# A change to a kernel

A Trainium2 kernel in raw Bass. Each change is traced through the code before it is run; then its result is given, and at the end why.

## The inputs

From the reference program:

~~~python
D_MODEL = 1024
BATCH = 1
SEQ = 512
DEPTH = 1
HEAD_DIM = 64
MIX_WIDTH = D_MODEL
A_WIDTH = D_MODEL // 4
A_HEADS = A_WIDTH // HEAD_DIM
A_DK = HEAD_DIM
A_DV = HEAD_DIM
B_WIDTH = D_MODEL // 2
B_BLOCKS = B_WIDTH // HEAD_DIM
B_CONV = 4
LRU_C = 8.0
C_WIDTH = MIX_WIDTH - A_WIDTH - B_WIDTH
C_HEADS = C_WIDTH // HEAD_DIM
C_DV = HEAD_DIM
C_DK = C_DV // 2
C_GATE_RANK = 16
C_GATE_NORM = 16.0
CHUNK = 64
D_FF = 2688
FFN_CONV = 3
EPS = 1e-6
F_FLOOR = 1e-20
IN_SIZES = (A_HEADS * A_DK, A_HEADS * A_DK, A_HEADS * A_DV, A_HEADS * A_DV,
            B_WIDTH, B_WIDTH,
            C_HEADS * C_DK, C_HEADS * C_DK, C_WIDTH, C_WIDTH, C_GATE_RANK)
IN_SPLITS = tuple(int(s) for s in np.cumsum(IN_SIZES)[:-1])
IN_COLS = int(sum(IN_SIZES))
DEPTH_2 = 2
Q_BLOCK = 128
N_MIXERS = 2
DIFF_HEADS = 8
DIFF_HEAD_DIM = D_MODEL // (2 * DIFF_HEADS)
SB_HEADS = 16
SB_HEAD_DIM = D_MODEL // SB_HEADS
N_GROUPS = 4
EXPERTS_PER_GROUP = 8
N_EXPERTS = N_GROUPS * EXPERTS_PER_GROUP
def setup_inputs(seed=0):
    out = dict(first_inputs(seed))
    for name, value in second_inputs(seed + 1).items():
        if name != "x":
            out[name + "_2"] = value
    return out
def setup_inputs(seed=0):
    import zlib
    import numpy as np
    out = dict(_drawn_inputs(seed))
    spreads = {}
    factors = {'rg_b_a': 4.77,
     'rg_b_x': 3.14,
     'gla_b_gate': 3.288,
     'gla_norm': 2.746,
     'norm1_g_2': 4.777,
     'norm2_g_2': 3.682,
     'diff_lambda_q2_2': 4.326,
     'diff_lambda_k2_2': 8.0,
     'diff_subln_g_2': 6.368,
     'router_group_b_2': 6.657,
     'router_expert_b_2': 7.187,
     'final_norm_g_2': 2.954}
    for name, (base, spread) in spreads.items():
        noise = np.random.default_rng([zlib.crc32(name.encode()), seed]).standard_normal(out[name].shape)
        drawn = base * np.exp(spread * noise) if base else spread * noise
        out[name] = jnp.asarray(drawn.astype(out[name].dtype))
    for name, factor in factors.items():
        out[name] = (out[name] * factor).astype(out[name].dtype)
    return out
~~~

## The kernel

This version passes the check below. Parts that the changes do not touch are left out, as marked.

~~~python
from contextlib import ExitStack, contextmanager
import concourse.bass as bass
from concourse import mybir
ALU = mybir.AluOpType
ACT = mybir.ActivationFunctionType
AX_X = mybir.AxisListType.X
F32 = mybir.dt.float32
I32 = mybir.dt.int32
U8 = mybir.dt.uint8
P = 128
T = 512
TT = T // P
D = 1024
KD = D // P
EPS = 1e-6
SUBLN_EPS = 1e-5
HEAD = 64
# ... lines 18 to 31 left out
GROUPS, PER_GROUP = 4, 8
E = GROUPS * PER_GROUP
HID = 512
KH = HID // P
BLOCK = 64
# ... lines 37 to 47 left out
class Chain:
    def __init__(self, eng, sem):
        self.eng, self.sem, self.n = eng, sem, 0
# ... lines 51 to 54 left out
    def after(self, n):
        self.eng.wait_ge(self.sem, n)
# ... lines 57 to 65 left out
class Stream:
    def __init__(self, kit, landed, count):
        self.kit, self.landed, self.pieces, self.count, self.at = kit, landed, [], list(count), []
        self.slots, self.slot, self.before, self.held = list(range(RING)), [], [], {}
    def rotate(self, *slots):
        self.slots = list(slots)
# ... lines 72 to 85 left out
    def view(self, n, chunks=KD, cols=512):
# ... lines 87 to 89 left out
    def wait(self, eng, n):
        eng.wait_ge(self.landed[self.slot[n]], self.at[n])
    def load(self, sp, n):
        before = self.before[n]
        if before:
            sp.wait_ge(self.kit.used[before.group][before.used], before.used_at)
        for dst, src in self.pieces[n].loads:
            sp.dma_start(dst, src).then_inc(self.landed[self.slot[n]], 16)
class Norm:
    def __init__(self, k, sems, counts, i, xn, apart):
        self.sems, self.counts, self.i, self.xn = sems, counts, i, xn
        self.banks = lambda tt: (k.ps[:, tt, :], k.ps[:, TT + tt, :]) if apart else (k.ps[:, 2 * tt, :], k.ps[:, 2 * tt + 1, :])
        self.ss, self.vr, self.rt, self.rstd = k.ss, k.vr, k.rt, k.rstd
    def after(self, eng, name, n):
        eng.wait_ge(self.sems[name], self.i * self.counts[name] + n)
NORM_COUNTS = {"sq": TT, "var": TT, "root": TT, "rstd_set": TT, "xn": TT, "turned": TT, "hT_act": TT, "hT_dve": TT}
ROW_NORM_COUNTS = {"sq": TT, "var": TT, "root": TT, "rstd_set": TT, "normed": TT}
def squares_scalar(act, k, s, tt, x_ready):
    x_ready(act, tt)
    col = slice(tt, tt + 1)
    act.activation(s.xn[:, tt, :], k.x[:, tt, :], ACT.Square, accum_out=s.ss[:, col]).then_inc(s.sems["sq"], 1)
    s.after(act, "var", tt + 1)
    act.activation(s.rt[:, col], s.vr[:, col], ACT.Sqrt).then_inc(s.sems["root"], 1)
def var_vector(dve, s, tt):
    col = slice(tt, tt + 1)
    s.after(dve, "sq", tt + 1)
    dve.tensor_scalar(s.vr[:, col], s.ss[:, col], 1.0 / D, EPS, ALU.mult, ALU.add).then_inc(s.sems["var"], 1)
def root_vector(dve, s, tt):
    col = slice(tt, tt + 1)
    s.after(dve, "root", tt + 1)
    dve.reciprocal(s.rstd[:, col], s.rt[:, col]).then_inc(s.sems["rstd_set"], 1)
    s.after(dve, "rstd_set", tt + 1)
# ... lines 122 to 124 left out
def scaled_vector(dve, k, s, tt):
    rstd_vector(dve, s, tt)
    dve.tensor_scalar(s.xn[:, tt, :], k.x[:, tt, :], s.rstd[:, tt:tt + 1], None, ALU.mult).then_inc(s.sems["xn"], 1)
def turn_tensor(pe, k, s, tt):
# ... lines 129 to 131 left out
        mm = pe.transpose(bank[:, c % 4 * P:(c % 4 + 1) * P], s.xn[:, tt, c::KD], k.ident[:, :])
    mm.then_inc(s.sems["turned"], 1)
def turned_scalar(act, k, s, tt):
    s.after(act, "turned", tt + 1)
    for c in range(4, KD):
        ins = act.activation(k.hT[:, c, tt * P:(tt + 1) * P], s.banks(tt)[1][:, (c - 4) * P:(c - 3) * P], ACT.Identity,
                             bias=s.shift(c), scale=s.gain(c))
    ins.then_inc(s.sems["hT_act"], 1)
def turned_vector(dve, k, s, tt):
# ... lines 141 to 144 left out
    ins.then_inc(s.sems["hT_dve"], 1)
def hT_ready(eng, s, tiles=TT):
# ... lines 147 to 151 left out
def gained_vector(dve, k, s, tt, gain):
    dve.scalar_tensor_tensor(out=k.x[:, tt, :], in0=k.x[:, tt, :], scalar=s.rstd[:, tt:tt + 1], in1=gain,
                             op0=ALU.mult, op1=ALU.mult).then_inc(s.sems["normed"], 1)
def features(pe, out, w, cols, x, chunks=KD):
    for c in range(chunks):
        mm = pe.matmul(out, w[:, c, cols], x[:, c, :], start=(c == 0), stop=(c == chunks - 1))
    return mm
def tokens(pe, out, x, tt, w, chunks=KD):
    for c in range(chunks):
        mm = pe.matmul(out, x[:, c, tt * P:(tt + 1) * P], w[:, c, :], start=(c == 0), stop=(c == chunks - 1))
# ... lines 162 to 175 left out
def job_order():
# ... lines 177 to 179 left out
    for n, (j, pieces) in enumerate(STEPS):
        gates = step_gates(n)
# ... lines 182 to 215 left out
def preps_for(unit):
    t, kind, i, _ = unit
# ... lines 218 to 238 left out
def first_block_tensor(pe, k):
# ... lines 240 to 308 left out
    def out_pair(tile, pair):
# ... lines 310 to 316 left out
        for c in range(TT):
            head = 2 * t if t < 2 else 2 * pair
            col = c % 2 * 256 + head * HEAD
# ... lines 320 to 348 left out
    for tt in range(TT):
# ... lines 350 to 377 left out
    for n, (j, pieces) in enumerate(STEPS):
        gates = step_gates(n)
# ... lines 380 to 408 left out
    for tt in range(TT):
# ... lines 410 to 412 left out
        for tt in range(TT):
# ... lines 414 to 418 left out
    for tt in range(TT):
# ... lines 420 to 423 left out
def first_block_scalar(act, k):
# ... lines 425 to 469 left out
    def head_norm(ready, m):
# ... lines 471 to 473 left out
        act.activation(k.onorm[:, :, :].rearrange("p t c -> p (t c)"), k.ps[:, 2:4, :].rearrange("p b c -> p (b c)"), ACT.Square).then_inc(s.osq, 1)
        act.wait_ge(s.ovar, m + 1)
        act.activation(k.hrt[:, m, :], k.hvar[:, m, :], ACT.Sqrt).then_inc(s.oroot, 1)
# ... lines 477 to 479 left out
    act.activation(k.sp_e[:, :], k.sp_e[:, :], ACT.Exp, scale=-1.0).then_inc(s.par_act, 1)
# ... lines 481 to 498 left out
    def decay_gate():
# ... lines 500 to 502 left out
        act.activation(k.f2c, k.f2c, ACT.Exp, scale=-1.0).then_inc(s.par_act, 1)
        act.wait_ge(s.par_act, 6)
        act.activation(k.f2c, k.f2c, ACT.Ln, bias=k.one_col, scale=1.0).then_inc(s.ln_ready, 1)
    def decays(tiles):
        act.wait_ge(s.par_pool, 1)
        for t in tiles:
            act.activation(k.th(t), k.ga[:, t, :], ACT.Tanh, scale=k.sp8[:, t:t + 1]).then_inc(s.B_tanh, 1)
            act.wait_ge(s.B_tanh, t + 1)
            act.activation(k.ga[:, t, :], k.ga[:, t, :], ACT.Exp, scale=k.sp8n[:, t:t + 1]).then_inc(s.B_a, 1)
    def roots(tiles):
        for t in tiles:
            act.wait_ge(s.B_square, t + 1)
            act.activation(k.th(t), k.th(t), ACT.Sqrt).then_inc(s.B_sqrt, 1)
    empty(18)
    for n, (j, _) in enumerate(STEPS):
# ... lines 518 to 547 left out
def first_block_vector(dve, k, ch):
# ... lines 549 to 613 left out
    def empty(t, kind, i=0, pair=0):
# ... lines 615 to 624 left out
        elif kind == "state":
# ... lines 626 to 628 left out
            for c in range(TT - 1):
                for h in range(tile.heads):
                    own = slice(h * HEAD, (h + 1) * HEAD)
                    r = tile.rows(h)
                    src = (a[r, c * P + h * HEAD:c * P + (h + 1) * HEAD] if t < 2 else
# ... lines 634 to 720 left out
    def head_sums(m):
        dve.wait_ge(s.osq, m + 1)
        sq = k.onorm[:, :, :].rearrange("p t (h d) -> p (t h) d", d=HEAD)
        ch.link(dve.tensor_reduce(k.hss[:, m, :], sq, AX_X, ALU.add))
        dve.tensor_scalar(k.hvar[:, m, :], k.hss[:, m, :], 1.0 / HEAD, EPS, ALU.mult, ALU.add).then_inc(s.ovar, 1)
    def head_scale(m, v, normed):
        dve.wait_ge(s.oroot, m + 1)
        sq = k.onorm[:, :, :].rearrange("p t (h d) -> p (t h) d", d=HEAD)
# ... lines 729 to 732 left out
        dve.tensor_tensor(k.onorm[:, :, :], k.onorm[:, :, :], v[:, :, 256:512], ALU.mult).then_inc(normed, 1)
# ... lines 734 to 745 left out
    for tt in range(TT):
        dve.wait_ge(s.w_out_done, tt + 1)
        for half in range(2):
# ... lines 749 to 889 left out
def ffn_tensor(pe, k):
# ... lines 891 to 908 left out
    for group in range(GROUPS_FFN):
        base = 4 * (group % 2)
        weights = weights_of(k, group)
# ... lines 912 to 934 left out
    for step in range(DOWN_STEPS):
        group = GROUPS_FFN + step
        half, r, sub = step // 4, step // 2 % 2, step % 2
# ... lines 938 to 943 left out
        weights = weights_of(k, group)
# ... lines 945 to 973 left out
    for half in range(2):
# ... lines 975 to 977 left out
    for tt in range(TT):
# ... lines 979 to 984 left out
def ffn_scalar(act, k):
# ... lines 986 to 1007 left out
    for half in range(2):
# ... lines 1009 to 1011 left out
        act.copy(k.down_part, k.ps[:, 7 * half, :]).then_inc(s.ffn_first_out, 1)
def ffn_vector(dve, k, ch, a):
# ... lines 1014 to 1035 left out
    def convolve(n, g):
        if n >= 2:
            dve.wait_ge(s.ffn_gelu, n - 1)
        out, src = k.conv[:, (n - 1) % 2, :], k.gpad[:, (n - 1) % 2, :]
# ... lines 1040 to 1083 left out
        add = lambda x, y: dve.tensor_tensor(x, x, y, ALU.add)
# ... lines 1085 to 1110 left out
    dve.wait_ge(s.gain_landed, 16)
    for tt in range(TT):
# ... lines 1113 to 1117 left out
        dve.wait_ge(k.row_norm.sems["normed"], tt + 1)
# ... lines 1119 to 1173 left out
        mm = pe.matmul(value_bank(k, v, n)[:, tt * 256:(tt + 1) * 256], x[:, c, tt * P:(tt + 1) * P], w[:, c, :],
                       start=(tt == 0 and c == 0), stop=(c == 3), skip_group_check=True)
    return mm
def values_tensor(pe, k, a, tt, between=None):
# ... lines 1178 to 1187 left out
def values_late_tensor(pe, k, a, v, tiles, before=None, behind=None):
# ... lines 1189 to 1201 left out
        for tt in tiles:
# ... lines 1203 to 1211 left out
def groups_tensor(pe, k, a):
    inputs = activations(k)
    for g in range(len(a.groups)):
# ... lines 1215 to 1220 left out
        weights = {1: w11, 2: w21, 3: w22, 4: t4, 5: t1, 6: t2, 7: w12}
# ... lines 1222 to 1252 left out
def sb_qkv_tensor(pe, k, a, t, cb):
    def third_placed():
        pe.wait_ge(cb.x_ready, TT - 1)
# ... lines 1256 to 1258 left out
    values_tensor(pe, k, a, 0, lambda: pe.wait_ge(cb.x_ready, 2))
# ... lines 1260 to 1263 left out
    values_late_tensor(pe, k, a, 0, (0,), lambda: pe.wait_ge(cb.x_ready, TT), lambda: turn_tensor(pe, k, a.norm, TT - 1))
# ... lines 1265 to 1303 left out
def input_sum(dve, k, a, n, tt):
    low, high, own = slice(0, 4), slice(4, 8), slice(tt * P, (tt + 1) * P)
    first, last = own, slice((tt + 2) * P, (tt + 3) * P)
# ... lines 1307 to 1332 left out
def value_third_vector(dve, k, a, v, ch):
    _, x12, x21, x22 = value_parts(k, v)
# ... lines 1335 to 1395 left out
    for _ in range(n):
# ... lines 1397 to 1399 left out
        c, tt, half = n // 4, n // 2 % 2, n % 2
# ... lines 1401 to 1406 left out
        mm = pe.matmul(k.ps[:, 2 * tt + half, :], k.oT[:, c, tt * P:(tt + 1) * P],
                       a.stream.view(a.first_piece + 6 + half)[:, c, :], start=(c == 0), stop=(c == KD - 1))
# ... lines 1409 to 1412 left out
        for half in range(2):
            a.stream.wait(pe, a.first_piece + 6 + half)
    for tt in range(TT):
# ... lines 1416 to 1432 left out
def out_proj_vector(dve, k, a, m, gate, tmp):
    dve.wait_ge(a.gate_ready, 1)
    for tt in range(TT):
        dve.wait_ge(a.out, tt + 1)
        halves = [t.rearrange("p (h n) -> p h n", h=2) for t in (tmp, gate)]
        dve.tensor_tensor(halves[0], k.ps[:, 2 * tt:2 * tt + 2, :], halves[1], ALU.mult).then_inc(a.gated, 1)
        dve.wait_ge(a.gated, tt + 1)
        dve.tensor_tensor(k.x[:, tt, :], k.x[:, tt, :], tmp, ALU.add).then_inc(a.x_ready, 1)
        dve.wait_ge(a.x_ready, tt + 1)
# ... lines 1442 to 1445 left out
def out_proj_scalar(act, k, a, m):
    def x_ready(eng, tt):
        eng.wait_ge(a.x_ready, tt + 1)
    for tt in range(TT):
# ... lines 1450 to 1459 left out
def diff_tensor(pe, k, a):
# ... lines 1461 to 1469 left out
    def turn(i):
# ... lines 1471 to 1473 left out
        for kt in range(i % TT + 1):
            cols = slice(kt * P, (kt + 1) * P)
# ... lines 1476 to 1488 left out
        for tt in range(TT):
# ... lines 1490 to 1509 left out
def diff_scalar(act, k, a):
    def exps(i):
        h, qt = divmod(i, TT)
        kw = (qt + 1) * P
        if h >= 3 and qt == 0:
            act.wait_ge(a.var, h - 2)
        for m in range(2):
# ... lines 1517 to 1519 left out
            act.activation(buf, buf, ACT.Exp, bias=k.nmax[:, i % 4, m:m + 1], scale=-1.0, accum_out=total).then_inc(a.exped, 1)
# ... lines 1521 to 1526 left out
    def squares(h):
        act.wait_ge(a.valued, TT * h + TT)
        if h:
            act.wait_ge(a.var, h)
        act.activation(k.square, k.ps[:, 6 + h % 2, :], ACT.Square).then_inc(a.squared, 1)
    def head_out(h):
        act.wait_ge(a.head_turned, h + 1)
        act.activation(k.oT[:, h, :], k.ps[:, 6 + h % 2, :], ACT.Copy, scale=k.subln[:, 0:1]).then_inc(a.oT_out, 1)
# ... lines 1535 to 1543 left out
def diff_vector(dve, k, a, ch):
# ... lines 1545 to 1562 left out
    def variance(h):
        total, var, root = k.first_sum[:, h % 3, :], k.head_var, k.head_root
# ... lines 1565 to 1572 left out
        dve.tensor_scalar(root.bitcast(I32), var.bitcast(I32), -0.5, RSQRT_BITS, ALU.mult, ALU.add).then_inc(a.var, 1)
    def normed(h):
        dve.wait_ge(a.rooted, h + 1)
        if h:
            dve.wait_ge(a.head_turned, h)
        dve.tensor_tensor(k.hd.rearrange("p (t d) -> p t d", t=TT), k.ps[:, 6 + h % 2, :].rearrange("p (t d) -> p t d", t=TT),
                          k.head_root.unsqueeze(2).to_broadcast([P, TT, P]), ALU.mult).then_inc(a.head_normed, 1)
# ... lines 1580 to 1589 left out
def diff_gpsimd(pool, k, a):
    def newton(h):
        y, t, steps = k.head_root, k.head_step, 4 * NEWTON * h
        pool.wait_ge(a.var, h + 1)
# ... lines 1594 to 1621 left out
def sb_tensor(pe, k, a):
    def scores(p):
        for c, (c0, _, tiles) in enumerate(SB_CHUNKS):
# ... lines 1625 to 1654 left out
    def values(p):
# ... lines 1656 to 1659 left out
        for kt in range(TT):
            for h in range(2):
                col = (2 * p + h) * HEAD
# ... lines 1663 to 1686 left out
def sb_scalar(act, k, a):
# ... lines 1688 to 1690 left out
    for p in range(SB_PAIRS + 1):
        if p >= 3:
            out(p - 3)
        if p < SB_PAIRS:
# ... lines 1695 to 1700 left out
            act.activation(log, log, ACT.Exp, scale=-1.0).then_inc(a.steps, 1)
            act.wait_ge(a.steps, 2 * p + 2)
            for h in range(2):
                act.activation(log[:, h, :], log[:, h, :], ACT.Ln, bias=k.one_col, scale=1.0).then_inc(a.logged, 1)
# ... lines 1705 to 1754 left out
        sp, carry = k.log[h // 2 % 2][:, h % 2, :], k.carry[:, h % 4, :]
# ... lines 1756 to 1767 left out
        mm = pe.matmul(k.ps[:, 2 * tt, 0:36], k.hT[:, c, tt * P:(tt + 1) * P], k.rw[:, c, :], start=(c == 0), stop=(c == KD - 1))
# ... lines 1769 to 1773 left out
    for src in range(TT):
        mm = pe.matmul(rank[:, src + 1:TT + 1, :], k.ones[:, :], k.sel[:, src:src + 1, :].to_broadcast([P, TT - src, E]),
                       start=(src == 0), stop=(src == TT - 1), skip_group_check=True)
# ... lines 1777 to 1783 left out
        mm = pe.matmul(k.ps[:, 3, 0:2 * PAIRS], k.slot_hot[:, n, :], k.row_hot[:, n, :, :].rearrange("p v g -> p (v g)"),
                       start=(n == 0), stop=(n == 2 * TT - 1))
# ... lines 1786 to 1789 left out
        mm = pe.matmul(k.ps[:, 7, 0:PAIRS], k.slot_hot[:, n, :], k.weight_hot[:, n, :], start=(n == 0), stop=(n == 2 * TT - 1))
    mm.then_inc(m.tabled, 1)
    keep_clock(pe, k, 5, 6)
def router_vector(dve, k, m, ch):
# ... lines 1794 to 1836 left out
    for tt in range(TT):
# ... lines 1838 to 1857 left out
    for half in range(2):
# ... lines 1859 to 1881 left out
    dve.tensor_scalar(k.meta[0:1, 0:1], f("pairs_more")[0:1, 0:1], float(E // 2 - 1), None, ALU.add).then_inc(m.routed, 1)
# ... lines 1883 to 1889 left out
def last_pair(eng, k, m):
    eng.wait_ge(m.routed, 1)
    return eng.value_load(k.meta[0:1, 0:1], min_val=E // 2 - 1, max_val=PAIRS - 1)
def moe_places(k, pair):
    ring = [k.ring[:, slot, :] for slot in range(RING)]
    if pair == 1:
        return k.spare[0:2], [k.spare[2], ring[0]], ring[1:3]
    if pair == 2:
        return ring[3:5], [ring[5], k.spare[0]], k.spare[1:3]
    return ring[0:2], ring[2:4], ring[4:6]
def moe_sync(sp, k, m, a, t):
    def weights(source, dst, expert, landed):
        src = source[bass.ds(expert, 1), :, :].rearrange("a (p k) n -> p (a k n)", p=P)
        sp.dma_start(dst, src).then_inc(landed, 16)
    def half_weights(source, dst, expert, chunks, half, landed):
        n = SLOT_F // 2
        src = source[expert, :, :].rearrange("(p k) n -> p k n", k=chunks)[:, half * chunks // 2:(half + 1) * chunks // 2, :]
        sp.dma_start(dst[:, half * n:(half + 1) * n].rearrange("p (k n) -> p k n", k=chunks // 2), src).then_inc(landed, 16)
# ... lines 1908 to 1927 left out
    sp.wait_ge(a.x_ready, TT)
# ... lines 1929 to 1932 left out
    sp.wait_ge(t.y_stored, 16)
    up(1, 0, m.up1_landed)
    places = moe_places(k, 1)
    for half in range(2):
        if half:
            sp.wait_ge(m.gated, 2)
# ... lines 1939 to 1941 left out
        half_weights(m.w_down, places[2][0], 2, KH, half, m.down1_landed)
    sp.wait_ge(m.upped, 2)
    down(1, 1, m.down1_landed)
    gate(2, 0, m.gate_landed)
    sp.wait_ge(m.downed, 2)
    gate(2, 1, m.gate_landed)
    up(2, 0, m.up_landed)
    sp.wait_ge(m.gated, 3)
    up(2, 1, m.up_landed)
    down(2, 0, m.down_landed)
    sp.wait_ge(m.upped, 3)
    down(2, 1, m.down_landed)
    gate(3, 0, m.gate1_landed)
    sp.wait_ge(m.downed, 3)
    gate(3, 1, m.gate1_landed)
    up(3, 0, m.up1_landed)
    sp.wait_ge(m.gated, 4)
    up(3, 1, m.up1_landed)
    down(3, 0, m.down1_landed)
    sp.wait_ge(m.upped, 4)
    down(3, 1, m.down1_landed)
    def later(i, gate_landed, up_landed, down_landed):
        experts = [sp.value_load(k.meta[0:1, bass.ds(i * 2 + 1 + b, 1)], min_val=0, max_val=E - 1) for b in range(2)]
        gates, ups, downs = moe_places(k, 0)
        sp.wait_ge(m.gated, i + 1)
        for b in range(2):
            weights(m.w_gate, gates[b], experts[b], gate_landed)
        sp.wait_ge(m.upped, i + 1)
        for b in range(2):
            weights(m.w_up, ups[b], experts[b], up_landed)
        sp.wait_ge(m.downed, i + 1)
        for b in range(2):
            weights(m.w_down, downs[b], experts[b], down_landed)
# ... lines 1975 to 1982 stand in the diff
def moe_tensor(pe, k, m, t):
    halves = (slice(0, BLOCK), slice(BLOCK, P))
    def hidden(i, pair, gate_landed, up_landed, first=False):
        places = moe_places(k, pair)
        pe.wait_ge(m.x_landed, i * 16 + 16)
        for c in range(KD):
            mm = pe.transpose(k.ps[:, c // 4, c % 4 * P:(c % 4 + 1) * P], k.xg[:, c::KD], k.ident[:, :])
        mm.then_inc(m.x_turned, 1)
        pe.wait_ge(m.xT_act, i + 1)
        pe.wait_ge(m.xT_dve, i + 1)
        pe.wait_ge(m.hidden, i + 1)
        for kind, (landed, done) in enumerate(((gate_landed, m.gated), (up_landed, m.upped))):
            pe.wait_ge(*landed)
            for c in range(KD):
                for b, slots in enumerate(halves):
                    w = places[kind][b].rearrange("p (k n) -> p k n", k=KD)
                    mm = pe.matmul(k.ps[slots, 2 + kind, :], k.xT[:, c, slots], w[:, c, :],
# ... lines 2000 to 2004 left out
        for c in range(KH):
            mm = pe.transpose(k.ps[:, 4, c * P:(c + 1) * P], k.hid[:, c::KH], k.ident[:, :])
# ... lines 2007 to 2009 left out
    def results(pair, landed):
        pe.wait_ge(*landed)
        for half in range(2):
            mm = down_half(pe, k, moe_places(k, pair)[2], half)
        mm.then_inc(m.downed, 1)
    for opened in (m.x_turned, m.gated, m.upped, m.downed, m.h_turned):
        pe.sem_inc(opened, 1)
    for pair in range(4):
        gate_landed, up_landed, down_landed = ((m.gate_landed, m.up_landed, m.down_landed),
# ... lines 2019 to 2023 left out
    last = last_pair(pe, k, m)
# ... lines 2025 to 2030 left out
        for b, slots in enumerate((slice(0, BLOCK), slice(BLOCK, P))):
# ... lines 2032 to 2035 left out
def moe_scalar(act, k, m):
    def pair(i):
        act.wait_ge(m.x_turned, i + 2)
        act.wait_ge(m.upped, i + 1)
        for c in range(KD // 2):
            ins = act.activation(k.xT[:, c, :], k.ps[:, 0, c * P:(c + 1) * P], ACT.Identity,
                                 bias=m.norm.shift(c), scale=m.norm.gain(c))
        ins.then_inc(m.xT_act, 1)
        act.wait_ge(m.gated, i + 2)
# ... lines 2045 to 2047 left out
        act.copy(k.hTt[:, :, :].rearrange("p c s -> p (c s)"), k.ps[:, 4, :]).then_inc(m.hT_out, 1)
    pair(0)
    pair(1)
    last = last_pair(act, k, m)
# ... lines 2052 to 2054 left out
def moe_vector(dve, k, m, a, t, ch):
    def hidden(i):
        dve.wait_ge(m.x_turned, i + 2)
        dve.wait_ge(m.upped, i + 1)
# ... lines 2059 to 2062 left out
        dve.wait_ge(m.upped, i + 2)
# ... lines 2064 to 2066 left out
    def results(i):
        dve.wait_ge(m.downed, i + 2)
        dve.wait_ge(t.y_stored, i * 16 + 16)
        dve.tensor_tensor(k.ys[:, :], k.ps[:, 5:7, :].rearrange("p b c -> p (b c)"), k.gate_m[:, :], ALU.mult).then_inc(m.y_dve, 1)
# ... lines 2071 to 2077 left out
    last = last_pair(dve, k, m)
    with dve.Fori(0, last - 2) as i:
        hidden(i + 2)
        results(i + 2)
    hidden(last)
    last_slots_vector(dve, k, m, ch, last, t.whole)
def last_slots_vector(dve, k, m, ch, last, whole):
    ch.mark(dve.tensor_copy(k.last_weight, k.slot_weight[:, bass.ds(last, 1)]))
    for tt in range(TT):
        done = ch.mark(dve.tensor_scalar(k.last_token[:, tt:tt + 1], k.slot_token[:, bass.ds(last, 1)], -float(tt * P), None, ALU.add))
    dve.wait_ge(m.hidden, last + 2)
    ch.after(done)
    for tt in range(TT):
        done = ch.mark(dve.tensor_scalar(k.last_hot[:, tt, :], k.count_up, k.last_token[:, tt:tt + 1], k.last_weight,
                                         ALU.is_equal, ALU.mult))
    for n, tt in enumerate(whole):
        for c in range(2):
            weight = k.weights[:, c * TT + tt:c * TT + tt + 1]
            done = ch.mark(dve.tensor_scalar(k.last_diag[:, 2 * n + c, :], k.ident[:, :], weight, None, ALU.mult))
    ch.after(done)
def last_results_tensor(pe, k, t, cb):
    pe.wait_ge(t.down_landed, 32)
# ... lines 2100 to 2105 stand in the diff
        pe.wait_ge(t.loaded[tt], 16)
    for half in range(2):
        cols = slice(half * 512, (half + 1) * 512)
        out = k.ps[:, bank + half, :]
        mm = pe.matmul(out, k.last_hot[:, tt, :], k.ys[:, cols], start=True, stop=not whole)
        for c in range(2 * whole):
            mm = pe.matmul(out, k.last_diag[:, 2 * t.whole.index(tt) + c, :], k.yg[:, 2 * tt + c, cols], start=False, stop=(c == 1))
    mm.then_inc(cb.placed, 1)
def combine_vector(dve, k, t, cb, tt, choices=(0, 1)):
    dve.wait_ge(t.loaded[tt], 16)
    for c in choices:
        dve.scalar_tensor_tensor(out=k.x[:, tt, :], in0=k.yg[:, 2 * tt + c, :], scalar=k.weights[:, c * TT + tt:c * TT + tt + 1],
                                 in1=k.x[:, tt, :], op0=ALU.mult, op1=ALU.add).then_inc(cb.combined, 1)
        dve.wait_ge(cb.combined, 2 * tt + c + 1)
def last_results_vector(dve, k, cb, half):
    dve.wait_ge(cb.halves, half + 1)
    cols = slice(half * 512, (half + 1) * 512)
    dve.tensor_tensor(k.ys[:, cols], k.ps[:, 5 + half, :], k.gate_m[:, cols], ALU.mult).then_inc(cb.ys_set, 1)
def placed_vector(dve, k, cb, tt, bank):
    dve.wait_ge(cb.placed, tt + 1)
    halves = k.x[:, tt, :].rearrange("p (h n) -> p h n", h=2)
    dve.tensor_tensor(halves, k.ps[:, bank:bank + 2, :], halves, ALU.add).then_inc(cb.x_ready, 1)
    dve.wait_ge(cb.x_ready, tt + 1)
def table_constants_gpsimd(pool, k, m):
    it = k.table_i
# ... lines 2131 to 2139 left out
def moe_gpsimd(pool, k, m, t):
    for tt in range(TT):
        m.norm.after(pool, "xn", tt + 1)
        pool.dma_start(k.x_rows[tt * P:(tt + 1) * P, :], k.xn[:, tt, :])\
            .then_inc(m.rows_stored if tt + 1 < TT else t.y_stored, 16)
    pool.memset(k.xg, 0.0).then_inc(m.xg_clear, 1)
def moe_rows_gpsimd(pool, k, w, m, a, t, l):
# ... lines 2147 to 2149 left out
    def scatter():
        rows = bass.IndirectOffsetOnAxis(ap=k.index_y, axis=0)
        pool.indirect_dma_start(t.y_rows, rows, k.ys, None, bounds_check=2 * T - 1, oob_is_err=False).then_inc(t.y_stored, 16)
    pool.wait_ge(m.rows_stored, 16 * (TT - 1))
    pool.wait_ge(t.y_stored, 16)
# ... lines 2155 to 2158 left out
    if l == 1:
        gain = w["final_norm_g"].rearrange("(a d) -> a d", a=1).to_broadcast([P, D])
        pool.dma_start(k.gain_2, gain).then_inc(a.gain_landed, 16)
    pool.wait_ge(a.gate_landed, 32 * 2)
    pool.tensor_tensor(k.gate_m, k.gate_m, k.gate_m_b, ALU.add).then_inc(a.gate_ready, 1)
    last = last_pair(pool, k, m)
    with pool.Fori(0, last) as i:
        pool.wait_ge(m.x_turned, i + 2)
        pool.tensor_copy(k.index_x, k.index[:, bass.ds(i + 1, 1)]).then_inc(m.xg_clear, 1)
# ... lines 2168 to 2172 left out
        pool.tensor_copy(k.index_y, k.index[:, bass.ds(i + PAIRS, 1)]).then_inc(m.y_indexed, 1)
# ... lines 2174 to 2193 left out
    for i, half in enumerate(LEVELS):
# ... lines 2195 to 2203 left out
    it = k.iota_i
# ... lines 2205 to 2210 left out
def parameters_vector(dve, k):
    s = k.s
    dve.wait_ge(s.rows_turned, 1)
    dve.tensor_copy(k.cols[:, :], k.ps[:, 7, 0:PARAMS]).then_inc(s.cols_ready, 1)
# ... lines 2215 to 2224 left out
def lambda_vector(dve, k):
# ... lines 2226 to 2231 left out
    dve.tensor_scalar(k.subln[:, :], k.col("subln", 0), 1.0 - LAMBDA_INIT, None, ALU.mult).then_inc(s.lam_steps, 1)
# ... lines 2233 to 2240 left out
def modulation_gpsimd(pool, k):
# ... lines 2242 to 2250 left out
    for l in range(2):
        for i, v in enumerate((0, 1, 3, 4)):
            pool.dma_start(k.mod[:, l, i, :], k.mod_rows[l, v, :].rearrange("(p k) -> p k", p=P)).then_inc(s.mod_landed, 16)
            pool.dma_start(k.modb[:, l, i, :], k.ada_b[l, v * D:(v + 1) * D].rearrange("(p k) -> p k", p=P)).then_inc(s.mod_landed, 16)
# ... lines 2255 to 2277 left out
def gate_row_loads(pool, k, a, l, v, out, tmp):
    pool.dma_start(out, k.mod_rows[l, v:v + 1, :].to_broadcast([P, D])).then_inc(a.gate_landed, 16)
    pool.dma_start(tmp, k.ada_b[l:l + 1, v * D:(v + 1) * D].to_broadcast([P, D])).then_inc(a.gate_landed, 16)
# ... lines 2281 to 2299 left out
    k.ps = ctx.enter_context(nc.psum_tensor("ps", [P, 8, 512], F32))
# ... lines 2301 to 2310 left out
    k.ident, k.ones, k.before = sb("ident", [P, P]), sb("ones", [P, P]), sb("before", [P, P])
    k.masks = sb("masks", [P, N_LEVELS, P], U8)
    k.cols = sb("cols", [P, PARAMS])
    k.col = lambda name, i: k.cols[:, PARAM_AT[name] + i:PARAM_AT[name] + i + 1]
# ... lines 2315 to 2321 left out
    k.ss, k.vr, k.rt, k.rstd = (sb(n, [P, TT]) for n in ("ss", "vr", "rt", "rstd"))
    k.meta = sb("meta", [1, 2 + MAX_BLOCKS], I32)
    k.xn_first, k.xn, k.xn_late = at(10764, TT, D), at(0, TT, D), at(10752, TT, D)
# ... lines 2325 to 2351 left out
    k.gain_1, k.zero, k.first_product, k.down_part = at(14852, D), at(15876, 512), at(17080, HALF_T), at(11780, T)
# ... lines 2353 to 2387 left out
    k.slot_token, k.slot_weight, k.last_token, k.last_weight = at(keep + 50, PAIRS), at(keep + 74, PAIRS), at(keep + 98, TT), at(keep + 102, 1)
    assert keep + 103 <= 17792
    k.last_hot, k.last_diag = at(10240, TT, P), at(9216, 4, P)
    k.xg, k.xT, k.sg, k.hid, k.hTt, k.ys = (at(8192, D), at(9216, KD, P), at(10240, HID), at(10752, HID), at(11264, KH, P),
                                            at(11776, D))
# ... lines 2393 to 2404 left out
    k.weights = route_at["weights"]
    route_at["w1"], route_at["w2"] = (k.weights[:, c * TT:(c + 1) * TT].rearrange("p (t a) -> p t a", a=1) for c in range(2))
    k.rw, k.rb = at(17792, KD, 36), at(18080, 36)
    k.gate_m, k.gate_m_b = at(off, D), at(off + D, D)
    off += 2 * D
    assert off + D <= 17336, off
    k.gain_2 = at(off, D)
    k.yg = at(0, 2 * TT, D)
def semaphores(nc, prefix, names):
    return [nc.alloc_semaphore(name=prefix + n) for n in names.split()]
@contextmanager
def part(nc):
    before = nc.snapshot_sems()
# ... lines 2418 to 2421 left out
def norm_group(nc, k, where, homes, rows):
    norm, row = ({name: nc.alloc_semaphore(name=where + prefix + name) for name in counts} if n else {}
# ... lines 2424 to 2426 left out
def piece(st, src, c0, n, at=0, width=512, chunks=KD):
    view = st.view(len(st.pieces), chunks, width)
    return view[:, :, at:at + n], src[:, :, c0:c0 + n]
def plan_first_block(k, w):
# ... lines 2431 to 2455 left out
    for half in (1, 0):
# ... lines 2457 to 2462 left out
    for group in range(0, GROUPS_FFN, 2):
        src = (gate, value)[group // 2 % 2]
# ... lines 2465 to 2467 left out
    for i, (half, r) in enumerate(DOWN_ORDER):
# ... lines 2469 to 2476 left out
    for half in range(2):
        st.add([piece(st, rows_tiled(w_out), half * 512, 512)], a, "out", TT)
def first_semaphores(nc, k):
    s = k.s = Kit()
    (s.constants, s.VA_gated, s.pool_chain, s.dve_chain,
# ... lines 2482 to 2488 left out
     s.dist_steps) = semaphores(
# ... lines 2490 to 2502 left out
    s.osq, s.ovar, s.oroot = semaphores(nc, "", "osq ovar oroot")
    return s
def layer_semaphores(nc, k, w, l, norm1, norm2):
# ... lines 2506 to 2508 left out
    a.piece_at = {n: i for i, (n, _) in enumerate(QKV_PIECES[("diff", "sb")[l]])}
    a.stream, a.first_piece = (k.stream1, k.stream2)[l], (k.diff_piece, 0)[l]
    (a.proj, a.proj_act, a.out, a.gated, a.x_ready, a.gate_landed, a.gate_ready, a.scored, a.valued,
     a.exped, a.oT_out) = semaphores(
        nc, f"attention{l}_", """proj proj_act out gated x_ready gate_landed gate_ready scored valued exped oT_out""")
    if l == 0:
        (a.biased, a.weighed, a.turned, a.turned_out, a.squared, a.var, a.newton, a.rooted, a.head_normed, a.head_turned) = semaphores(
            nc, "diff_", """biased weighed turned turned_out squared var newton rooted head_normed head_turned""")
    else:
        (a.steps, a.logged, a.softplus, a.summed, a.later_ready, a.gain_landed, a.masked, a.added, a.carried) = semaphores(
            nc, "sb_", """steps logged softplus summed later_ready gain_landed masked added carried""")
# ... lines 2520 to 2525 left out
    else:
        a.prod, a.first_out, a.evac, a.sums, a.mixed = semaphores(nc, "sb_", "prod first_out evac sums mixed")
        a.prod_at = a.first_at = a.evac_at = a.sums_at = a.mixed_at = 0
    k.used[("diff", "sb")[l]] = {"proj": a.proj, "out": a.out, "evac": a.evac}
    (m.router_landed, m.logits, m.diffs, m.exps, m.chosen, m.ranked, m.routed, m.rows_stored, m.x_landed,
     m.x_turned, m.xT_act, m.xT_dve, m.gate_landed, m.up_landed, m.down_landed, m.gated, m.upped, m.downed, m.hidden,
     m.silu, m.h_turned, m.hT_out, m.y_dve, m.xg_clear, m.y_indexed, m.table_ready, m.hot, m.tabled, m.indexed,
     m.gate1_landed, m.up1_landed, m.down1_landed, m.half_gated) = semaphores(
        nc, f"moe{l}_", """router_landed logits diffs exps chosen ranked routed rows_stored x_landed x_turned xT_act
        xT_dve gate_landed up_landed down_landed gated upped downed hidden silu h_turned hT_out y_dve
        xg_clear y_indexed table_ready hot tabled indexed
        gate1_landed up1_landed down1_landed half_gated""")
    m.w_gate, m.w_up, m.w_down = (w[n][l] for n in ("expert_w_gate", "expert_w_up", "expert_w_down"))
    a.norm, m.norm = norm1, norm2
    for v, n in enumerate((norm1, norm2)):
        n.gain = lambda c, v=v: k.mod[:, l, 2 * v + 1, c:c + 1]
# ... lines 2542 to 2554 stand in the diff
        diff_gpsimd(pool, k, a)
    else:
        pool.memset(k.minus_ones, -1.0)
        pool.memset(k.far, 0.0).then_inc(a.later_ready, 1)
        pool.wait_ge(a.later_ready, 1)
        pool.affine_select(out=k.far, in_=k.far, compare_op=ALU.is_gt, fill=-F_FAR, base=0,
                           pattern=[[1, P]], channel_multiplier=-1)
        pool.affine_select(out=k.minus_later, in_=k.minus_ones, compare_op=ALU.is_ge, fill=0.0, base=0,
                           pattern=[[-1, P]], channel_multiplier=1).then_inc(a.later_ready, 1)
# ... lines 2564 to 2566 left out
    t = k.tails[l]
# ... lines 2568 to 2570 left out
def router_loads(sp, k, w, m, l):
# ... lines 2572 to 2574 left out
    sp.dma_start(k.rb[:, GROUPS:36], w["router_expert_b"][l:l + 1].rearrange("a g e -> a (g e)").to_broadcast([P, E]))\
        .then_inc(m.router_landed, 16)
def small_loads(sp, k, w):
    s = k.s
    for i, name in enumerate(("q1", "k1", "q2", "k2")):
# ... lines 2580 to 2584 left out
    for l in range(2):
        for i, name in enumerate(("norm1_g", "norm2_g")):
            sp.dma_start(k.gains[:, 2 + 2 * l + i, :], w[name][l].rearrange("(p k) -> p k", p=P)).then_inc(s.gains_landed, 16)
def first_part(nc, k, w):
# ... lines 2589 to 2593 left out
    def x_landed(eng, tt):
        eng.wait_ge(s.x_landed[tt], 16)
    def x1(eng, tt):
        eng.wait_ge(s.x1_ready, 2 * tt + 2)
    def x2(eng, tt):
        eng.wait_ge(s.x2_ready, tt + 1)
    def x2_normed(eng, tt):
        eng.wait_ge(k.row_norm.sems["normed"], tt + 1)
    with nc.Block() as block:
        @block.sync
        def _(sp):
# ... lines 2605 to 2620 left out
        def _(pool):
# ... lines 2622 to 2627 left out
            pool.dma_start(k.gain_1, w["norm_final"].rearrange("(a d) -> a d", a=1).to_broadcast([P, D])).then_inc(s.gain_landed, 16)
# ... lines 2629 to 2638 left out
        def _(act):
# ... lines 2640 to 2675 left out
        def _(pe):
# ... lines 2677 to 2684 left out
        def _(dve):
# ... lines 2686 to 2711 left out
            out_proj_vector(dve, k, a, m, k.gate_diff, k.tmp_diff)
            router_vector(dve, k, m, ch)
            moe_vector(dve, k, m, a, k.tails[0], ch)
def second_part(nc, k, w, out):
    first, last = (combine_semaphores(nc, l) for l in range(2))
    tail_semaphores(k.tails[1], 1, lambda name: nc.alloc_semaphore(name=name))
    chain, stored = semaphores(nc, "second_", "dve_chain stored")
    (norm1, norm2), (final,) = norm_group(nc, k, "second_", ((k.xn, False), (k.xn, False)), 1)
    norm1.banks = lambda tt: (k.ps[:, 6, :], k.ps[:, 7, :])
# ... lines 2721 to 2728 stand in the diff
            for n in range(8):
                a.stream.load(sp, n)
            router_loads(sp, k, w, m, 1)
            moe_sync(sp, k, m, a, k.tails[1])
            for tt in range(TT):
                final.after(sp, "normed", tt + 1)
                sp.dma_start(out[0, tt * P:(tt + 1) * P, :], k.x[:, tt, :]).then_inc(stored, 16)
            sp.wait_ge(stored, 16 * TT)
        @block.gpsimd
        def _(pool):
            attention_gpsimd(pool, k, w, a, m, 1)
        @block.scalar
        def _(act):
            act.preload_act_table(ACT.Sqrt)
            for tt in range(TT):
                squares_scalar(act, k, norm1, tt, x_ready)
                if tt == 2:
                    qkv_scalar(act, k, a)
                turned_scalar(act, k, norm1, tt)
            groups_scalar(act, k, a)
            act.preload_act_table_set("natural_log_exp_and_others")
            sb_scalar(act, k, a)
            out_proj_scalar(act, k, a, m)
# ... lines 2752 to 2759 stand in the diff
            last_results_tensor(pe, k, t, first)
            for tt in range(2):
                placed_tensor(pe, k, t, first, tt, 2 * tt)
            sb_qkv_tensor(pe, k, a, t, first)
            pe.wait_ge(a.later_ready, 2)
            sb_tensor(pe, k, a)
# ... lines 2766 to 2774 stand in the diff
            t = k.tails[0]
            combine_vector(dve, k, t, first, 0)
            last_results_vector(dve, k, first, 0)
            combine_vector(dve, k, t, first, 1, (0,))
            last_results_vector(dve, k, first, 1)
            combine_vector(dve, k, t, first, 1, (1,))
            for tt in range(TT):
                placed_vector(dve, k, first, tt, (0, 2, 4, 4)[tt])
                if tt in (1, 2):
# ... lines 2784 to 2795 left out
                        input_sum(dve, k, a, n, 0)
                if tt + 2 < TT:
                    combine_vector(dve, k, t, first, tt + 2)
            for n in range(4):
                input_sum(dve, k, a, n, 1)
            values_vector(dve, k, a, ch)
            groups_vector(dve, k, a, ch)
            dve.wait_ge(a.later_ready, 2)
            sb_vector(dve, k, a)
# ... lines 2805 to 2825 stand in the diff
        place(k, nc, ctx)
        k.mod_parts = nc.dram_tensor("modulation_parts", [4, ADA_PIECES * 512], F32).ap()
        k.mod_dram = nc.dram_tensor("modulation", [1, ADA_PIECES * 512], F32).ap()
        k.mod_rows = k.mod_dram.rearrange("a (l v n) -> (a l) v n", l=2, v=6)
        k.x_rows = nc.dram_tensor("token_rows", [T, D], F32).ap()
        k.tails = [Kit(), Kit()]
        for l, t in enumerate(k.tails):
            t.y_rows = nc.dram_tensor(f"output_rows{l}", [2 * T, D], F32).ap()
        tail_semaphores(k.tails[0], 0, lambda name: ctx.enter_context(nc.semaphore(name)))
        k.ada_b, k.rg_w_a, k.rg_w_x = w["ada_b"], w["rg_w_a"], w["rg_w_x"]
# ... lines 2836 to 2842 left out
        k.stream2 = Stream(k, k.stream1.landed, k.stream1.count)
# ... lines 2844 to 2885 left out
~~~

## The check

Each version is built for the chip and then run in the instruction-level simulator with its race detector on. The run must end, and the outputs must be finite and agree with the reference within bounds. A version can fail by a data race, a semaphore race, a deadlock, NaN or inf, wrong values, a read of memory that it has not written, or a refusal by the build. The simulator fills memory that was never written with NaN and refuses most reads of bytes that still belong to an earlier tile. The race detector takes semaphore waits and drains, with what follows from them, as order. Queue order serves between TensorE's matmuls and transposes, except in the row-tile case below; on another engine it does not order a compute instruction's write after an earlier compute instruction's read, whatever the distance. It also counts as data races, when nothing orders them, two engines on one PSUM bank and 32-partition quadrant, reads included; two matmuls from different row tiles of one tiling mode into one bank and quadrant; and two Pool instructions in which different Q7 cores both read or both write the same 16 partitions, the cores being counted from each operand's start partition. A wait on an engine's compute instruction covers its earlier compute instructions. Most reads of SBUF or PSUM bytes last written under another tensor's name are refused, padding included.

## Change 1, to the kernel above

~~~diff
--- before.py
+++ after.py
@@ -1975,8 +1975,30 @@
     last = last_pair(sp, k, m)
     with sp.Fori(0, last - 4) as i:
         later(i + 4, m.gate_landed, m.up_landed, m.down_landed)
-    later(last, m.gate1_landed, m.up1_landed, t.down_landed)
+    if not t.by_halves:
+        later(last, m.gate1_landed, m.up1_landed, t.down_landed)
+        sp.wait_ge(t.y_stored, last * 16 + 16)
+        load_results(sp, k, t)
+        return
+    experts = [sp.value_load(k.meta[0:1, bass.ds(last * 2 + 1 + b, 1)], min_val=0, max_val=E - 1) for b in range(2)]
+    gates, ups, downs = moe_places(k, 0)
+    def down_part(chunks, cols, landed):
+        for b in range(2):
+            src = m.w_down[bass.ds(experts[b], 1), :, :].rearrange("a (p k) n -> p (a k) n", p=P)[:, chunks, cols]
+            sp.dma_start(downs[b].rearrange("p (k n) -> p k n", k=KH)[:, chunks, cols], src).then_inc(landed, 16)
+    sp.wait_ge(m.gated, last + 1)
+    for b in range(2):
+        weights(m.w_gate, gates[b], experts[b], m.gate1_landed)
+    sp.wait_ge(m.upped, last + 1)
+    for b in range(2):
+        weights(m.w_up, ups[b], experts[b], m.up1_landed)
+    sp.wait_ge(m.downed, last + 1)
+    down_part(slice(0, KH), slice(0, 512), t.down_landed)
     sp.wait_ge(t.y_stored, last * 16 + 16)
+    load_results(sp, k, t)
+    down_part(slice(0, KH // 2), slice(512, D), t.right_landed[0])
+    down_part(slice(KH // 2, KH), slice(512, D), t.right_landed[1])
+def load_results(sp, k, t):
     for tt in range(TT):
         src = t.y_rows.rearrange("(c t p) d -> p t c d", c=2, t=TT)[:, tt, :, :]
         sp.dma_start(k.yg[:, 2 * tt:2 * tt + 2, :], src).then_inc(t.loaded[tt], 16)
@@ -2100,6 +2122,76 @@
     for half in range(2):
         down_half(pe, k, moe_places(k, 0)[2], half).then_inc(cb.halves, 1)
     pe.wait_ge(cb.ys_set, 2)
+FINAL_BANKS = (5, 7)
+def final_results_tensor(pe, k, t, cb):
+    def down_part(half, chunks):
+        for c in chunks:
+            for b, slots in enumerate((slice(0, BLOCK), slice(BLOCK, P))):
+                w = moe_places(k, 0)[2][b].rearrange("p (k n) -> p k n", k=KH)
+                mm = pe.matmul(k.ps[slots, FINAL_BANKS[half], :], k.hTt[:, c, slots], w[:, c, half * 512:(half + 1) * 512],
+                               start=(c == 0), stop=(c == KH - 1))
+        return mm
+    def place_half(tt, half):
+        mm = pe.matmul(k.ps[:, 2 * tt + half, :], k.last_hot[:, tt, :], k.ys[:, half * 512:(half + 1) * 512], start=True, stop=True)
+        mm.then_inc(cb.placed_right if half else cb.placed, 1)
+    pe.wait_ge(t.down_landed, 32)
+    down_part(0, range(KH)).then_inc(cb.halves, 1)
+    pe.wait_ge(cb.ys_set, 1)
+    for tt in range(TT):
+        place_half(tt, 0)
+    pe.wait_ge(t.right_landed[0], 32)
+    down_part(1, range(KH // 2))
+    pe.wait_ge(t.right_landed[1], 32)
+    down_part(1, range(KH // 2, KH)).then_inc(cb.halves, 1)
+    pe.wait_ge(cb.ys_set, 2)
+    for tt in range(TT):
+        place_half(tt, 1)
+def final_half_vector(dve, k, cb, tt, half):
+    dve.wait_ge(cb.placed_right if half else cb.placed, tt + 1)
+    cols = slice(half * 512, (half + 1) * 512)
+    dve.tensor_tensor(k.x[:, tt, cols], k.ps[:, 2 * tt + half, :], k.x[:, tt, cols], ALU.add)\
+        .then_inc(cb.right_ready if half else cb.left_ready, 1)
+def final_ys_vector(dve, k, cb, half):
+    dve.wait_ge(cb.halves, half + 1)
+    cols = slice(half * 512, (half + 1) * 512)
+    dve.tensor_tensor(k.ys[:, cols], k.ps[:, FINAL_BANKS[half], :], k.gate_m[:, cols], ALU.mult).then_inc(cb.ys_set, 1)
+def final_vector(dve, k, t, cb, a, final):
+    def normed(tt):
+        root_vector(dve, final, tt)
+        dve.wait_ge(cb.right_ready, tt + 1)
+        gained_vector(dve, k, final, tt, k.gain_2)
+    combine_vector(dve, k, t, cb, 0)
+    combine_vector(dve, k, t, cb, 1, (0,))
+    final_ys_vector(dve, k, cb, 0)
+    combine_vector(dve, k, t, cb, 1, (1,))
+    final_half_vector(dve, k, cb, 0, 0)
+    combine_vector(dve, k, t, cb, 2)
+    final_half_vector(dve, k, cb, 1, 0)
+    final_half_vector(dve, k, cb, 2, 0)
+    combine_vector(dve, k, t, cb, 3)
+    final_half_vector(dve, k, cb, 3, 0)
+    final_ys_vector(dve, k, cb, 1)
+    dve.wait_ge(cb.left_squared, TT)
+    dve.tensor_scalar(k.vr[:, 0:TT], k.last_token, 1.0 / D, EPS, ALU.mult, ALU.add).then_inc(final.sems["var"], 1)
+    dve.wait_ge(a.gain_landed, 16)
+    for tt in range(TT):
+        final_half_vector(dve, k, cb, tt, 1)
+        if tt:
+            normed(tt - 1)
+    normed(TT - 1)
+def final_scalar(act, k, cb, final):
+    for tt in range(TT):
+        act.wait_ge(cb.left_ready, tt + 1)
+        act.activation(final.xn[:, tt, 0:512], k.x[:, tt, 0:512], ACT.Square, accum_out=k.last_token[:, tt:tt + 1])\
+            .then_inc(cb.left_squared, 1)
+    for tt in range(TT):
+        col = slice(tt, tt + 1)
+        act.wait_ge(cb.right_ready, tt + 1)
+        act.activation(final.xn[:, tt, 512:D], k.x[:, tt, 512:D], ACT.Square, accum_out=k.ss[:, col]).then_inc(final.sems["sq"], 1)
+        if tt == 0:
+            final.after(act, "var", 1)
+        final.after(act, "sq", tt + 1)
+        act.activation(k.rt[:, col], k.ss[:, col], ACT.Sqrt, bias=k.vr[:, col], scale=1.0 / D).then_inc(final.sems["root"], 1)
 def placed_tensor(pe, k, t, cb, tt, bank):
     whole = tt in t.whole
     if whole:
@@ -2542,13 +2634,17 @@
         n.shift = lambda c, v=v: k.mod[:, l, 2 * v, c:c + 1]
     return a, m
 def tail_semaphores(t, l, new):
-    t.whole = (TT - 2, TT - 1) if l else ()
+    t.whole, t.by_halves = (), l == 1
+    t.right_landed = [new(f"tail{l}_right_landed{n}") for n in range(2 * l)]
     t.y_stored, t.down_landed = new(f"tail{l}_y_stored"), new(f"tail{l}_down_landed")
     t.loaded = [new(f"tail{l}_loaded{tt}") for tt in range(TT)]
 def combine_semaphores(nc, l):
     cb = Kit()
     cb.halves, cb.ys_set, cb.placed, cb.combined, cb.x_ready = semaphores(
         nc, f"combine{l}_", "halves ys_set placed combined x_ready")
+    if l:
+        cb.placed_right, cb.left_ready, cb.right_ready, cb.left_squared = semaphores(
+            nc, f"combine{l}_", "placed_right left_ready right_ready left_squared")
     return cb
 def attention_gpsimd(pool, k, w, a, m, l):
     if l == 0:
@@ -2721,8 +2817,6 @@
     a, m = layer_semaphores(nc, k, w, 1, norm1, norm2)
     def x_ready(eng, tt):
         eng.wait_ge(first.x_ready, tt + 1)
-    def x_last(eng, tt):
-        eng.wait_ge(last.x_ready, tt + 1)
     with nc.Block() as block:
         @block.sync
         def _(sp):
@@ -2752,8 +2846,7 @@
             router_scalar(act, k, m)
             moe_scalar(act, k, m)
             act.preload_act_table(ACT.Sqrt)
-            for tt in range(TT):
-                squares_scalar(act, k, final, tt, x_last)
+            final_scalar(act, k, last, final)
         @block.tensor
         def _(pe):
             t = k.tails[0]
@@ -2766,9 +2859,7 @@
             out_proj_tensor(pe, k, a, m, begun=2)
             router_tensor(pe, k, m)
             moe_tensor(pe, k, m, k.tails[1])
-            last_results_tensor(pe, k, k.tails[1], last)
-            for tt in range(TT):
-                placed_tensor(pe, k, k.tails[1], last, tt, 2 * tt)
+            final_results_tensor(pe, k, k.tails[1], last)
         @block.vector
         def _(dve):
             ch = Chain(dve, chain)
@@ -2805,21 +2896,7 @@
             out_proj_vector(dve, k, a, m, k.gate_sb, k.tmp_sb)
             router_vector(dve, k, m, ch)
             moe_vector(dve, k, m, a, k.tails[1], ch)
-            t = k.tails[1]
-            combine_vector(dve, k, t, last, 0)
-            last_results_vector(dve, k, last, 0)
-            combine_vector(dve, k, t, last, 1, (0,))
-            last_results_vector(dve, k, last, 1)
-            combine_vector(dve, k, t, last, 1, (1,))
-            placed_vector(dve, k, last, 0, 0)
-            placed_vector(dve, k, last, 1, 2)
-            dve.wait_ge(a.gain_landed, 16)
-            for tt in range(TT):
-                var_vector(dve, final, tt)
-                if tt + 2 < TT:
-                    placed_vector(dve, k, last, tt + 2, 2 * tt + 4)
-                root_vector(dve, final, tt)
-                gained_vector(dve, k, final, tt, k.gain_2)
+            final_vector(dve, k, k.tails[1], last, a, final)
 def two_block_kernel(nc, w, out):
     with ExitStack() as ctx:
         k = Kit()
~~~

### Trace

1. Hunks, in order.
- `moe_sync`: with `t.by_halves`, the last pair's down weights load in three parts on `t.down_landed` and `t.right_landed[0..1]`; the `yg` loads become `load_results`.
- New `final_results_tensor`, `final_half_vector`, `final_ys_vector`, `final_vector`, `final_scalar`: down products in banks 5 and 7, placements in banks `2*tt+half`; they touch `k.ys`, `k.x`, `final.xn`, `k.last_token`, `k.vr`, `k.ss`, `k.rt`.
- `tail_semaphores`: `whole` is empty, `by_halves` is true for l=1, two `right_landed` semaphores.
- `combine_semaphores`: four more semaphores for l=1.
- `second_part`: `x_last` goes, and three engines call the new functions.

2. Weight DMAs. Each `down_part` issues two DMAs of +16, so each semaphore reaches 32, and TensorE waits for 32 on each. The destination `downs[b]` is viewed as [128, 4, 1024]. The parts are columns 0:512 of chunks 0-3, columns 512:1024 of chunks 0-1, and the same columns of chunks 2-3, all disjoint. `wait_ge(m.downed, last + 1)` precedes all three, so the previous pair's reads are done. `down_part(0, ...)` on TensorE reads only columns 0:512 while the right parts land. The gate and up loads have the waits and semaphores of `later(last, ...)`. No overlap is left open here.

3. Bank map. Left placements go to banks 0, 2, 4, 6 and right placements to 1, 3, 5, 7. The left down product is in bank 5, the right one in bank 7. So bank 5 is reused by tile 2's right half and bank 7 by tile 3's right half.

4. Does a right placement overwrite bank 5 or 7 while VectorE reads it? `final_ys_vector(0)` reads bank 5 and raises `ys_set` to 1. `final_ys_vector(1)` reads bank 7 and raises it to 2. All `place_half(tt, 1)` stand behind `pe.wait_ge(cb.ys_set, 2)`, which closes both.

5. Left phase. After `ys_set` ≥ 1 TensorE writes banks 0, 2, 4, 6 and raises `placed` to 1..4. VectorE reads bank `2*tt` after `placed` ≥ tt+1. Meanwhile `down_part(1, ...)` writes only bank 7, which VectorE reads after `halves` ≥ 2. `start=(c == 0)` is set once per slot half. Slots 0:64 and 64:128 are different quadrants, and the Trainium skill's page PSUM — Partial Sum Buffer states that groups in different quadrants of one bank are independent. The pause between chunks 1 and 2 issues no other matmul to bank 7.

6. Earlier readers of these banks. ScalarE's copy of bank 4 into `hTt` raises `m.hT_out`. The wait for it lies in lines 2007 to 2009, which are left out. The last readers of banks 1-3, and the last reader of bank 7 in the router, are left out too. Among printed lines, banks 5:7 (that is 5 and 6) were last read by `results(last-1)`. That read precedes `final_ys_vector(0)` on VectorE, so `ys_set` ≥ 1 covers it for the write to bank 6. It also covers `hidden(last)` on VectorE.

7. `k.ys` against the scatter. `final_ys_vector` writes `ys`, and the last Pool scatter reads it. SyncE waits `y_stored` ≥ last*16+16 before `load_results`. VectorE waits `t.loaded[0]` in `combine_vector(…, 0)` first, so that chain orders the write. The left placements read columns 0:512 and the second write goes to 512:1024, which are disjoint.

8. Removed `whole` path. Tiles 2 and 3 formerly got their `yg` terms through `last_diag`. Now `combine_vector` runs for all four tiles. `combined` goes 1, 2 (tile 0), 3, 4 (tile 1, split), 5, 6, 7, 8, and each wait `2*tt+c+1` is met by the instruction just before it. Each `final_half_vector(tt, 0)` follows the completed combine of its tile: tile 0 after 2, tile 1 after 4, tile 2 after 6, tile 3 after 8. The loop over `whole` in `last_slots_vector` is empty, and `ch.after(done)` then waits on the last `last_hot` write.

9. ScalarE reads against VectorE writes of `k.x`. The left Square reads `x[:, tt, 0:512]` after `left_ready` ≥ tt+1, when that tile's combine is finished. The right add writes columns 512:1024 only, after `left_squared` ≥ 4. `gained_vector` rewrites the whole row after `root` ≥ tt+1. That Sqrt waited on `sq` ≥ tt+1, which covers both Squares of the tile. It also follows `right_ready` ≥ tt+1. The row is closed on both sides.

10. Does `final.xn` overwrite live `yg`? If the norm's home were `k.xn` = `at(0, TT, D)`, it would alias `k.yg` = `at(0, 8, D)`: `xn[tt]` is `yg` row tt. Left Square tt writes row tt, columns 0:512, after `left_ready` ≥ tt+1. Rows 0 and 1 are read by combine 0, done before `left_ready` 1. Rows 2 and 3 are read by combine 1, done before `left_ready` 2. Squares 2 and 3 come later still. The DMAs into these rows finished at `loaded[0]` and `loaded[1]`. The actual home is set in lines 2424 to 2426, left out. A home at `xn_late` (10752 upward) would cover `hTt` at 11264 and `ys` at 11776, which are live during the left Squares; the printed lines do not show that home.

11. `k.last_token` as accumulator target. It is [128, TT], written by VectorE and last read when `last_hot` is built. `ch.after(done)` and `left_ready` order ScalarE's writes after those reads. VectorE reads it after `left_squared` ≥ 4. Whether `accum_out` overwrites or adds to old contents, the Trainium skill does not say. `squares_scalar` uses `s.ss` in every norm without a printed clear, and `Norm` maps every norm to `k.ss`, so the results there require overwriting.

12. Arithmetic. vr = left/1024 + EPS, and rt = Sqrt(ss/1024 + vr), which is the root of the mean square plus EPS. `var` is raised once, and the only wait is `final.after(act, "var", 1)` with i=0 for the single row norm. For tt ≥ 1 the bias read follows that wait on the same queue. `final.after(act, "sq", tt + 1)` orders the same-engine read of `ss`. A [128,1] bias with an immediate scale is legal, by the Trainium skill's page ScalarE: Activation LUTs. Earlier readers of `vr` on ScalarE are covered by `left_squared`.

13. Deadlock. VectorE at tt=0 waits `placed_right` 1, which needs `ys_set` 2, already issued. At tt=1 it adds, then `normed(0)` waits `root` 1. That needs `right_ready` 1, `var` 1 and `sq` 1, all raised earlier. At tt=3 `normed(2)` runs, then `normed(3)` with `right_ready` 4. `halves` 2 needs the right DMAs, issued after `y_stored`, which does not depend on the tail. `normed` reaches 1..4 for the output stores. There is no cycle. The six added semaphores cannot be totalled from the printed lines.

14. Weighing. No printed line leaves a race, a miscount or a wrong value. The riskiest new accesses are the right placements into banks 5 and 7, closed by `pe.wait_ge(cb.ys_set, 2)`, and the earlier writes of `final.xn`, closed over `yg` by `left_ready`. Remaining doubt sits in the unprinted home of `final.xn` and the semaphore total. The forecast is a pass.

Verdict before the run: it passes the check (chance of passing: 77 in 100).

### Result

The version passed the check. It also gave the right result on a Trainium2 chip.

## Why change 1 passed

A near version failed with a semaphore race:

~~~text
SemaphoreRace: PE (I-10017) waits for semaphore $127 tail1_down_landed >= 32, which can be met by SP (I-7917) (incremented it to 16), SP (I-7918) (incremented it to 32) and also by SP (I-7918) (incremented it to 32), SP (I-7932) (incremented it to 48): on hardware the wait may pass after either.
~~~

From that version to this one:

~~~diff
--- before.py
+++ after.py
@@ -1983,8 +1983,8 @@
     experts = [sp.value_load(k.meta[0:1, bass.ds(last * 2 + 1 + b, 1)], min_val=0, max_val=E - 1) for b in range(2)]
     gates, ups, downs = moe_places(k, 0)
-    def down_part(chunks, cols):
+    def down_part(chunks, cols, landed):
         for b in range(2):
             src = m.w_down[bass.ds(experts[b], 1), :, :].rearrange("a (p k) n -> p (a k) n", p=P)[:, chunks, cols]
-            sp.dma_start(downs[b].rearrange("p (k n) -> p k n", k=KH)[:, chunks, cols], src).then_inc(t.down_landed, 16)
+            sp.dma_start(downs[b].rearrange("p (k n) -> p k n", k=KH)[:, chunks, cols], src).then_inc(landed, 16)
     sp.wait_ge(m.gated, last + 1)
     for b in range(2):
@@ -1994,9 +1994,9 @@
         weights(m.w_up, ups[b], experts[b], m.up1_landed)
     sp.wait_ge(m.downed, last + 1)
-    down_part(slice(0, KH), slice(0, 512))
+    down_part(slice(0, KH), slice(0, 512), t.down_landed)
     sp.wait_ge(t.y_stored, last * 16 + 16)
     load_results(sp, k, t)
-    down_part(slice(0, KH // 2), slice(512, D))
-    down_part(slice(KH // 2, KH), slice(512, D))
+    down_part(slice(0, KH // 2), slice(512, D), t.right_landed[0])
+    down_part(slice(KH // 2, KH), slice(512, D), t.right_landed[1])
 def load_results(sp, k, t):
     for tt in range(TT):
@@ -2140,7 +2140,7 @@
     for tt in range(TT):
         place_half(tt, 0)
-    pe.wait_ge(t.down_landed, 64)
+    pe.wait_ge(t.right_landed[0], 32)
     down_part(1, range(KH // 2))
-    pe.wait_ge(t.down_landed, 96)
+    pe.wait_ge(t.right_landed[1], 32)
     down_part(1, range(KH // 2, KH)).then_inc(cb.halves, 1)
     pe.wait_ge(cb.ys_set, 2)
@@ -2636,4 +2636,5 @@
 def tail_semaphores(t, l, new):
     t.whole, t.by_halves = (), l == 1
+    t.right_landed = [new(f"tail{l}_right_landed{n}") for n in range(2 * l)]
     t.y_stored, t.down_landed = new(f"tail{l}_y_stored"), new(f"tail{l}_down_landed")
     t.loaded = [new(f"tail{l}_loaded{tt}") for tt in range(TT)]
~~~

The most fragile place is the split load of the last pair's down weights. SyncE issues six DMAs in three pairs, and between the pairs it waits only on `t.y_stored`, so pairs can be in flight together.

In the near version all six raised `t.down_landed`, and TensorE waited for 32, 64 and 96. The message names the wait for 32 (I-10017): I-7917 and I-7918, likely the left pair, meet it, but so do I-7918 and I-7932, likely the first right-half DMA. TensorE could then read columns 0:512 of one expert's weights before they land; not run on a chip.

The rule comes from the message and agrees with the Trainium skill's page DMA: Bandwidth & Descriptors: DMAs in flight on one semaphore can fill each other's count, and completion is not in issue order on a queue.

The passing version gives each pair its own semaphore: `down_part(slice(0, KH // 2), slice(512, D), t.right_landed[0])` and likewise `t.right_landed[1]`, with `pe.wait_ge(t.right_landed[0], 32)`. Each wait is for 2 × 16 = 32, the full total of that semaphore, so only both DMAs meet it. The original kernel's `pe.wait_ge(t.down_landed, 32)` was safe the same way: only two printed DMAs raised it.

The reuse of banks 5 and 7 is closed by `pe.wait_ge(cb.ys_set, 2)`.

The trace in hindsight. Step 2 decided it: each part has two DMAs of 16 on its own semaphore and a wait for 32. It gave that count without asking whether a later DMA could fill it, and step 14 ranked banks 5 and 7 and `final.xn` as riskier. Steps 6 and 10 rested on left-out lines, step 11 on an inference about `accum_out`, step 13 on an unformed semaphore total. The pass settles these for the check: no race on banks 1 to 4 or 7, no harmful alias of `final.xn`, and six more semaphores fit. The right result on the chip supports the inference that `accum_out` does not add to the old `k.last_token` values.

To carry over. When a load is split into parts that are awaited separately, list every DMA that raises each semaphore and check that each DMA that a wait does not count is ordered after that wait or after the DMAs that the wait counts; a DMA ordered after neither can meet the wait early.
